# A change to a kernel

A Trainium2 kernel in Tile for eight cores. Each change is traced through the code before it is run; then its result is given, and at the end why.

## The inputs

From the reference program:

~~~python
D_MODEL = 1024
BATCH = 1
SEQ = 1024
DEPTH = 1
CHUNK = 64
D_MIX = D_MODEL
CONV_WIDTH = D_MIX // 2
CONV_GROUPS = 8
CONV_K = 3
HGRN_WIDTH = D_MIX - CONV_WIDTH
HGRN_HEADS = 4
HGRN_DK = HGRN_WIDTH // HGRN_HEADS
HGRN_DV = HGRN_WIDTH // HGRN_HEADS
N_PROJ_SLOTS = 7
PROJ_WIDTH = 3 * CONV_WIDTH + 4 * HGRN_WIDTH
MEM_LEN = 256
XATTN_HEADS = 4
XATTN_HEAD_DIM = D_MODEL // XATTN_HEADS
N_GROUPS = 4
EXPERTS_PER_GROUP = 4
N_EXPERTS = N_GROUPS * EXPERTS_PER_GROUP
TOPK_IN_GROUP = 2
D_EXPERT = D_MODEL // 2
EPS = 1e-6
kernel_name = "hymba_conv_hgrn2_xattn_hiermoe_block"
_drawn_inputs = setup_float32
def setup_float32(seed: int = 0) -> dict:
    key = jax.random.key(0)
    ks = jax.random.split(key, 24)
    f32 = jnp.float32
    def nrm(k, shape, scale):
        return jax.random.normal(k, shape, f32) * scale
    def gain(k, shape):
        return 1.0 + 0.02 * jax.random.normal(k, shape, f32)
    return {
        "x": jax.random.normal(ks[0], (BATCH, SEQ, D_MODEL), f32),
        "mem": jax.random.normal(ks[1], (BATCH, MEM_LEN, D_MODEL), f32),
        "mix_norm": gain(ks[2], (DEPTH, D_MODEL)),
        "w_in": nrm(ks[3], (DEPTH, D_MODEL, PROJ_WIDTH), D_MODEL ** -0.5),
        "conv_w": nrm(ks[4], (DEPTH, CONV_K, CONV_WIDTH), CONV_K ** -0.5),
        "hgrn_lb": jax.random.normal(ks[5], (DEPTH + 1, HGRN_WIDTH), f32),
        "hgrn_norm": gain(ks[6], (DEPTH, HGRN_WIDTH)),
        "w_out": nrm(ks[7], (DEPTH, D_MIX, D_MODEL), D_MIX ** -0.5),
        "xattn_norm": gain(ks[8], (DEPTH, D_MODEL)),
        "mem_norm": gain(ks[9], (DEPTH, D_MODEL)),
        "w_q": nrm(ks[10], (DEPTH, D_MODEL, D_MODEL), D_MODEL ** -0.5),
        "w_kv": nrm(ks[11], (DEPTH, D_MODEL, 2 * D_MODEL), D_MODEL ** -0.5),
        "w_o": nrm(ks[12], (DEPTH, D_MODEL, D_MODEL), D_MODEL ** -0.5),
        "ffn_norm": gain(ks[13], (DEPTH, D_MODEL)),
        "w_group": nrm(ks[14], (DEPTH, D_MODEL, N_GROUPS), D_MODEL ** -0.5),
        "b_group": nrm(ks[15], (DEPTH, N_GROUPS), 0.01),
        "w_expert": nrm(ks[16], (DEPTH, D_MODEL, N_EXPERTS), D_MODEL ** -0.5),
        "b_expert": nrm(ks[17], (DEPTH, N_EXPERTS), 0.01),
        "w_gate": nrm(ks[18], (DEPTH, N_EXPERTS, D_MODEL, D_EXPERT), D_MODEL ** -0.5),
        "w_up": nrm(ks[19], (DEPTH, N_EXPERTS, D_MODEL, D_EXPERT), D_MODEL ** -0.5),
        "w_down": nrm(ks[20], (DEPTH, N_EXPERTS, D_EXPERT, D_MODEL), D_EXPERT ** -0.5),
        "final_norm": gain(ks[21], (D_MODEL,)),
    }
def setup_float32(seed=0):
    import zlib
    import numpy as np
    out = dict(_drawn_inputs(seed))
    spreads = {}
    factors = {'hgrn_norm': 3.512,
     'xattn_norm': 7.599,
     'mem_norm': 8.0,
     'ffn_norm': 2.733,
     'b_group': 64.0,
     'b_expert': 24.082,
     'final_norm': 7.539}
    for name, (base, spread) in spreads.items():
        noise = np.random.default_rng([zlib.crc32(name.encode()), seed]).standard_normal(out[name].shape)
        drawn = base * np.exp(spread * noise) if base else spread * noise
        out[name] = __import__('jax').numpy.asarray(drawn.astype(out[name].dtype))
    for name, factor in factors.items():
        out[name] = (out[name] * factor).astype(out[name].dtype)
    return out
def setup_inputs():
    return {k: jnp.asarray(v).astype(jnp.bfloat16) for k, v in setup_float32(0).items()}
~~~

## The kernel

This version passes the check below.

~~~python
import numpy as np
import concourse.bass as bass
from concourse import mybir
BF = mybir.dt.bfloat16
FH = mybir.dt.float16
F32 = mybir.dt.float32
ALU = mybir.AluOpType
ACT = mybir.ActivationFunctionType
AX = mybir.AxisListType
GROUP = [list(range(8))]
CORES = ("core_a", "core_b", "hbm")
EPS = 1e-6
CAP = 32
TAGS = {
    "t4": "memT0 memT1 h1T EA memin mf0 mf1 h1f hid sil og xs0 xs1 ys0 ys1 x1 x2",
    "t2": "ez uu ff lbt lb oml EDq EDk Xq Xk sg ccs cva wo wq wqT of lbr",
    "t1": "kk kT qT qs vv ks X1 X2 X3 qe ssend yb EL disp wdisp wtmp wdT hnr idf",
    "hx": "h1 h1l h2 h3 h3n cvt mh00 mh01 mh10 mh11 gv vw h2T h3T pe pT yT",
    "xys": "lfh qw",
}
TAG_BUFS = {"t4": 8, "t2": 8, "t1": 10, "hx": 4, "xys": 1}
def input_shard_spec():
    return {
        "x": (None, CORES, None),
        "w_q": (None, "hbm", ("core_a", "core_b")),
        "w_o": (None, ("core_a", "core_b"), "hbm"),
        "w_gate": (None, CORES, None, None),
        "w_up": (None, CORES, None, None),
        "w_down": (None, CORES, None, None),
    }
def _decay_matrices():
    u = np.arange(128)[:, None]
    t = np.arange(128)[None, :]
    mats = []
    for blk in (128, 64, 32):
        base = (t // blk) * blk
        mid = base + blk // 2
        late = t >= mid
        q = late & (u >= mid) & (u <= t)
        k = (~late) & (u > t) & (u < mid)
        mats.append((q | k).astype(np.float16))
    mats.append((u <= t).astype(np.float16))
    m = (t // 16) * 16 + 7
    d = ((u > m) & (u <= t)).astype(np.float16) - ((u > t) & (u <= m)).astype(np.float16)
    mats.append(d)
    mats.append((u > t).astype(np.float16))
    mats.append((u < t).astype(np.float16))
    mats.append(np.eye(128, dtype=np.float16))
    s32 = np.arange(128)[:, None] % 32
    t32 = np.arange(32)[None, :]
    mats.append((s32 <= t32).astype(np.float16))
    return np.concatenate(mats, axis=1)
def _core_table():
    tab = np.zeros((8, 16), np.float32)
    for c in range(8):
        tab[c, :c] = 1.0
        if c:
            tab[c, 8 + c - 1] = 1.0
    return tab
def kernel(tc, ins, outs):
    nc = tc.nc
    out = outs[0]
    pid = nc.partition_id()
    head = nc.snap(pid // 2) if hasattr(nc, "snap") else pid // 2
    consts = nc.inline_tensor(_decay_matrices(), "cmats")
    coretab = nc.inline_tensor(_core_table(), "coretab")
    E = mybir.EngineType
    with tc.tile_pool(name="sb", bufs=1) as sb, tc.tile_pool(name="wp", bufs=7) as wp, tc.tile_pool(
        name="ps", bufs=6, space=bass.MemoryType.PSUM
    ) as psp:
        tags = {}
        for tag, names in TAGS.items():
            for n in names.split():
                tags[n] = tag
        def T(shape, dt, name):
            if name in tags:
                return sb.tile(shape, dt, name=name, tag=tags[name], bufs=TAG_BUFS[tags[name]])
            return sb.tile(shape, dt, name=name)
        def PS(dt=F32):
            return psp.tile([128, 512 if dt == F32 else 1024], dt, name="ps", tag="ps", bufs=6)
        def RES(name):
            return psp.tile([128, 512], F32, name=name, tag="res", bufs=2)
        blall = T([128, 8, 4], F32, "blall")
        Sall = T([128, 8, 512], FH, "Sall")
        uall = T([128, 8, 8], FH, "uall")
        Gall = [T([128, 8, 512], FH, "Gall%d" % i) for i in range(2)]
        VWall = T([128, 8, 1024], FH, "VWall")
        xrecv = [T([128, 8, 256], FH, "xrecv%d" % i) for i in range(2)]
        yrecv = [T([128, 2, 1024], FH, "yrecv%d" % e) for e in range(2)]
        oall = VWall[:].bitcast(BF)
        DEP = mybir.DependencyInfo(mybir.DependencyClass.Sync, mybir.DependencyReason.DATA)
        chain = []
        def big(dst, src, behind=None):
            d = nc.sync.dma_start(out=dst, in_=src)
            if behind is not None:
                tc.add_manual_dep(d.ins, behind.name, DEP, reason="leave the queues to the send")
            if len(chain) >= 3:
                tc.add_manual_dep(d.ins, chain[-3].ins.name, DEP, reason="pace the weight loads")
            chain.append(d)
            return d
        V = nc.vector
        A = nc.scalar
        P = nc.gpsimd
        with tc.manual_schedule(engines={E.PE, E.Activation, E.DVE, E.Pool, E.SP}), tc.collective(
            replica_groups=GROUP,
            shared_outs=[t[:] for t in (blall, Sall, uall, *Gall, VWall, *xrecv, *yrecv)],
            sems=11,
        ) as cc:
            sb_, ss_, su_, sg0, sg1, sv_, sx0, sx1, sy0, sy1, so_ = cc.sems
            def last():
                t = cc.last_trigger
                return t.ins if hasattr(t, "ins") else t
            def bcast(dst, src, sem, pat="R p f -> S p R f", kind="repeat", after=None):
                cc.remote_dma_broadcast_einops(dst, src, remote_sem=sem, **{kind: pat})
                if after is not None:
                    tc.add_manual_dep(last(), after.ins.name, DEP, reason="send behind the weight loads")
                cc.wait_inc(sem, 16, acquire=[dst])
            A.preload_act_table_set("natural_log_exp_and_others")
            xin = T([128, 1024], BF, "xin")
            nc.sync.dma_start(out=xin[:], in_=ins["x"][0])
            rows = {}
            def row(i, n):
                s = ins[n][0:1, :] if len(ins[n].shape) == 2 else ins[n][:].unsqueeze(0)
                rows[i] = sb.tile([128, 1024], BF, name="row%d" % i, tag="row", bufs=3)
                nc.sync.dma_start(out=rows[i][:], in_=s.broadcast_to([128, 1024]))
            row(0, "mix_norm")
            cm = T([128, 8 * 128 + 32], FH, "cm")
            nc.sync.dma_start(out=cm[:], in_=consts[:, :])
            ident = cm[:, 896:1024]
            mask32 = cm[:, 1024:1056]
            win = ins["w_in"][0].rearrange("(k p) c -> p k c", p=128)
            W = {}
            def load_slot(nm, s):
                W[nm] = wp.tile([128, 8, 512], BF, name="w_" + nm, tag="wbig")
                for i in range(2):
                    big(W[nm][:, i * 4 : i * 4 + 4, :], win[:, i * 4 : i * 4 + 4, s * 512 : (s + 1) * 512])
            load_slot("hf", 4)
            lbr = T([128, 2, 512], BF, "lbr")
            for i in range(2):
                nc.sync.dma_start(out=lbr[:, i, :], in_=ins["hgrn_lb"][i : i + 1, :].broadcast_to([128, 512]))
            load_slot("hq", 3)
            load_slot("hi", 5)
            memin = T([128, 2, 1024], BF, "memin")
            big(memin[:], ins["mem"][0].rearrange("(a p) d -> p a d", p=128))
            row(1, "mem_norm")
            wkv = wp.tile([128, 2, 8, 256], BF, name="wkv", tag="wbig")
            kvsrc = ins["w_kv"][0].rearrange("(k p) c -> p k c", p=128)
            big(wkv[:, 0], kvsrc[:, :, bass.ds(head * 256, 256)])
            wq = T([128, 4, 256], BF, "wq")
            big(wq[:], ins["w_q"][0].rearrange("(k p) c -> p k c", p=128))
            load_slot("cc", 1)
            load_slot("cx", 2)
            load_slot("hg", 6)
            hnr = T([128, 512], BF, "hnr")
            nc.sync.dma_start(out=hnr[:], in_=ins["hgrn_norm"][0:1, :].broadcast_to([128, 512]))
            row(2, "xattn_norm")
            cwr = T([12, 128], BF, "cwr")
            nc.sync.dma_start(out=cwr[:], in_=ins["conv_w"][0].rearrange("j (a c) -> (j a) c", c=128))
            load_slot("cb", 0)
            big(wkv[:, 1], kvsrc[:, :, bass.ds(head * 256 + 1024, 256)])
            wo = T([128, 2, 512], BF, "wo")
            big(wo[:], ins["w_o"][0].rearrange("(k p) c -> p k c", p=128))
            wout = [wp.tile([128, 4, 1024], BF, name="wout%d" % i, tag="wbig") for i in range(2)]
            wosrc = ins["w_out"][0].rearrange("(k p) c -> p k c", p=128)
            for i in range(4):
                if i == 3:
                    wlast = chain[-1]
                big(wout[i // 2][:, 2 * (i % 2) : 2 * (i % 2) + 2, :], wosrc[:, 2 * i : 2 * i + 2, :])
            msk = T([128, 16], F32, "msk")
            P.dma_start(out=msk[:], in_=coretab[bass.ds(pid, 1), :].broadcast_to([128, 16]))
            epsb = T([128, 2], F32, "epsb")
            V.memset(epsb[:, 0:1], EPS)
            V.memset(epsb[:, 1:2], 1.0)
            one = epsb[:, 1:2]
            Amat = T([128, 4, 128], FH, "Amat")
            V.memset(Amat[:], 0.0)
            zero = Amat[:].rearrange("p h t -> p (h t)")
            iot = T([128, CAP], F32, "iot")
            P.iota(iot[:], pattern=[[1, CAP]], base=-1000, channel_multiplier=0, allow_small_or_imprecise_dtypes=True)
            ident_bf = T([128, 128], BF, "ident_bf")
            P.tensor_copy(ident_bf[:], ident)
            junk = T([128, 1024], BF, "junk")
            idf = T([128, 128], F32, "idf")
            P.tensor_copy(idf[:], ident)
            MM = nc.tensor.matmul
            def warm(p, n):
                for _ in range(n):
                    MM(p[:], lhsT=zero[:, 0:128], rhs=zero, start=True, stop=True)
            def rstd(src, nm):
                ss = T([128, 1], F32, "ss_" + nm)
                A.activation(junk[:], src, ACT.Square, accum_out=ss[:])
                rs = T([128, 1], F32, "rs_" + nm)
                A.activation(rs[:], ss[:], ACT.Ln, scale=1.0 / 1024, bias=epsb[:, 0:1])
                A.activation(rs[:], rs[:], ACT.Exp, scale=-0.5)
                return ss, rs
            def scaled(src, rs, gi, dst, hh):
                sl = slice(hh * 512, hh * 512 + 512)
                V.scalar_tensor_tensor(dst[:, sl], src[:, sl], rs[:], rows[gi][:, sl], ALU.mult, ALU.mult)
            def tposes(src, n, idn=None, dt=FH):
                pt = PS(dt)
                for k in range(n):
                    nc.tensor.transpose(pt[:, k * 128 : (k + 1) * 128], src(k), ident if idn is None else idn)
                return pt
            def v4(pt, a=0, b=4):
                return pt[:, a * 128 : b * 128].rearrange("p (a b) -> p a b", b=128)
            def evac8(pt, dst, n=8):
                half = n // 2
                A.activation(dst(0, half), v4(pt, 0, half), ACT.Copy)
                V.tensor_copy(dst(half, n), v4(pt, half, n))
            h1f = T([128, 1024], F32, "h1f")
            h1 = T([128, 1024], FH, "h1")
            h1l = T([128, 1024], FH, "h1l")
            h1T = T([128, 2, 8, 128], FH, "h1T")
            pw = PS()
            warm(pw, 9)
            ss1, rs1 = rstd(xin[:], "n1")
            for hh in range(2):
                sl = slice(hh * 512, hh * 512 + 512)
                scaled(xin, rs1, 0, h1f, hh)
                A.activation(h1[:, sl], h1f[:, sl], ACT.Copy)
            for hh in range(2):
                sl = slice(hh * 512, hh * 512 + 512)
                V.tensor_tensor(h1l[:, sl], h1f[:, sl], h1[:, sl], ALU.subtract)
            pt0 = tposes(lambda k: h1[:, k * 128 : (k + 1) * 128], 8)
            pt1 = tposes(lambda k: h1l[:, k * 128 : (k + 1) * 128], 8)
            evac8(pt0, lambda a, b: h1T[:, 0, a:b, :])
            evac8(pt1, lambda a, b: h1T[:, 1, a:b, :])
            rr = T([128, 1], F32, "rr")
            irr = T([128, 2], F32, "irr")
            A.activation(rr[:], ss1[:], ACT.Ln, scale=1.0 / 1024, bias=one)
            A.activation(irr[:, 0:1], rr[:], ACT.Exp, scale=0.5)
            A.activation(rr[:], rr[:], ACT.Exp, scale=-0.5)
            lbt = T([128, 512], F32, "lbt")
            lb = T([128, 512], F32, "lb")
            oml = T([128, 512], F32, "oml")
            V.tensor_tensor(lbt[:], lbr[:, 1, :], lbr[:, 0, :], ALU.subtract)
            V.tensor_scalar(lbt[:], lbt[:], 43.0, None, ALU.min)
            A.activation(lbt[:], lbt[:], ACT.Exp)
            A.activation(lbt[:], lbt[:], ACT.Ln, bias=one)
            A.activation(lb[:], lbt[:], ACT.Exp, scale=-1.0)
            V.tensor_scalar(oml[:], lb[:], -1.0, 1.0, ALU.mult, ALU.add)
            V.tensor_scalar(irr[:, 1:2], irr[:, 0:1], 1.0 / 16, None, ALU.mult)
            def proj(nm, n=2, p=None):
                p = PS() if p is None else p
                for i in range(n):
                    for k in range(8):
                        MM(p[:], lhsT=h1T[:, i, k, :], rhs=W[nm][:, k, :],
                           start=(i == 0 and k == 0), stop=(i == n - 1 and k == 7))
                return p
            zf = proj("hf")
            zq = proj("hq")
            zv = proj("hi", 1)
            ez = T([128, 512], F32, "ez")
            uu = T([128, 512], F32, "uu")
            ff = T([128, 512], F32, "ff")
            V.tensor_scalar(ez[:], zf[:], -43.0, None, ALU.max)
            A.activation(ez[:], ez[:], ACT.Exp, scale=-1.0)
            A.activation(ez[:], ez[:], ACT.Ln, bias=one)
            A.activation(ez[:], ez[:], ACT.Exp, scale=-1.0)
            qs = T([128, 512], FH, "qs")
            V.tensor_copy(qs[:], zq[:])
            V.tensor_tensor(uu[:], oml[:], ez[:], ALU.mult)
            V.tensor_tensor(ff[:], uu[:], lb[:], ALU.add)
            kk = T([128, 512], FH, "kk")
            P.tensor_tensor(kk[:], oml[:], uu[:], ALU.subtract)
            A.activation(ff[:], ff[:], ACT.Ln)
            rsm = [rstd(memin[:, 0, :], "m0")[1]]
            lfh = T([128, 2, 512], FH, "lfh")
            V.tensor_copy(lfh[:, 0, :], ff[:])
            V.tensor_tensor(lfh[:, 1, :], ff[:], lfh[:, 0, :], ALU.subtract)
            vv = T([128, 512], FH, "vv")
            A.activation(vv[:], zv[:], ACT.Copy)
            memT = [T([128, 8, 256], FH, "memT0")]
            mf, mh = [], []
            def mem_scale(a):
                mf.append(T([128, 1024], F32, "mf%d" % a))
                mh.append([T([128, 1024], FH, "mh%d0" % a)])
                for hh in range(2):
                    sl = slice(hh * 512, hh * 512 + 512)
                    scaled(memin[:, a, :], rsm[a], 1, mf[a], hh)
                    A.activation(mh[a][0][:, sl], mf[a][:, sl], ACT.Copy)
            def mem_tpose(a, lo):
                pt = tposes(lambda k: mh[a][lo][:, k * 128 : (k + 1) * 128], 8)
                V.tensor_copy(memT[lo][:, :, a * 128 : a * 128 + 128], v4(pt, 0, 8))
            EA = T([128, 4, 512], FH, "EA")
            blast = T([128, 4], F32, "blast")
            def decay(h):
                pa = PS()
                for i in range(2):
                    MM(pa[:], lhsT=lfh[:, i, h * 128 : h * 128 + 128], rhs=cm[:, 0:512],
                       start=(i == 0), stop=(i == 1))
                V.tensor_copy(blast[:, h : h + 1], pa[:, 511:512])
                A.activation(EA[:, h, :], pa[:], ACT.Exp)
            def projT(nm, p=None):
                p = PS() if p is None else p
                for a in range(4):
                    for k in range(8):
                        MM(p[:, a * 128 : a * 128 + 128], lhsT=W[nm][:, k, a * 128 : a * 128 + 128],
                           rhs=h1T[:, 0, k, :], start=(k == 0), stop=(k == 7))
                return p
            pl = PS()
            for i in range(2):
                MM(pl[:], lhsT=cm[:, 640:768], rhs=lfh[:, i, :], start=(i == 0), stop=(i == 1))
            EL = T([128, 512], FH, "EL")
            A.activation(EL[:], pl[:], ACT.Exp)
            mem_scale(0)
            ks = T([128, 512], FH, "ks")
            V.tensor_tensor(ks[:], kk[:], EL[:], ALU.mult)
            rsm.append(rstd(memin[:, 1, :], "m1")[1])
            ptq = tposes(lambda k: qs[:, k * 128 : (k + 1) * 128], 4)
            ptk = tposes(lambda k: kk[:, k * 128 : (k + 1) * 128], 4)
            qT = T([128, 4, 128], FH, "qT")
            V.tensor_copy(qT[:], v4(ptq))
            kT = T([128, 4, 128], FH, "kT")
            V.tensor_copy(kT[:], v4(ptk))
            pst = PS()
            for h in range(4):
                MM(pst[:, h * 128 : h * 128 + 128], lhsT=ks[:, h * 128 : h * 128 + 128],
                   rhs=vv[:, h * 128 : h * 128 + 128], start=True, stop=True)
            ssend = T([128, 512], FH, "ssend")
            V.tensor_copy(ssend[:], pst[:])
            bcast(Sall[:], ssend[:], ss_)
            mem_tpose(0, 0)
            for h in range(4):
                decay(h)
            bcast(blall[:], blast[:], sb_)
            mem_scale(1)
            pd = PS()
            for h in range(4):
                for i in range(2):
                    MM(pd[:, h * 128 : h * 128 + 128], lhsT=lfh[:, i, h * 128 : h * 128 + 128],
                       rhs=cm[:, 512:640], start=(i == 0), stop=(i == 1))
            EDq = T([128, 512], F32, "EDq")
            EDk = T([128, 512], F32, "EDk")
            A.activation(EDq[:], pd[:], ACT.Exp)
            A.activation(EDk[:], pd[:], ACT.Exp, scale=-1.0)
            wqT = T([128, 2, 4, 128], BF, "wqT")
            ptw = PS(BF)
            for et in range(2):
                for dtile in range(4):
                    i = et * 4 + dtile
                    nc.tensor.transpose(ptw[:, i * 128 : i * 128 + 128], wq[:, dtile, et * 128 : et * 128 + 128], ident_bf[:])
            A.activation(wqT[:].rearrange("p a b c -> p (a b c)"), ptw[:], ACT.Copy)
            mem_tpose(1, 0)
            pcc = projT("cc")
            ccs = T([128, 512], F32, "ccs")
            A.activation(ccs[:], pcc[:], ACT.Copy)
            kvT = T([128, 2, 2, 256], FH, "kvT")
            def kvproj(i):
                p = PS()
                nlo = 1
                for et in range(2):
                    for lo in range(nlo):
                        for k in range(8):
                            MM(p[:, et * 256 : et * 256 + 256], lhsT=wkv[:, i, k, et * 128 : et * 128 + 128],
                               rhs=memT[lo][:, k, :], start=(lo == 0 and k == 0), stop=(lo == nlo - 1 and k == 7))
                hi = kvT[:, i].rearrange("p a b -> p (a b)")
                A.activation(hi, p[:], ACT.Copy)
            X = [T([128, 4, 128], FH, "X%d" % (i + 1)) for i in range(3)]
            for lv, blk in enumerate((128, 64, 32)):
                hb = blk // 2
                e4 = EA[:, :, lv * 128 : lv * 128 + 128].rearrange("p h (b t) -> p h b t", t=blk)
                x4 = X[lv][:].rearrange("p h (b t) -> p h b t", t=blk)
                k4 = kT[:].rearrange("p h (b t) -> p h b t", t=blk)
                q4 = qT[:].rearrange("p h (b t) -> p h b t", t=blk)
                V.tensor_tensor(x4[:, :, :, 0:hb], k4[:, :, :, 0:hb], e4[:, :, :, 0:hb], ALU.mult)
                V.tensor_tensor(x4[:, :, :, hb:blk], q4[:, :, :, hb:blk], e4[:, :, :, hb:blk], ALU.mult)
            Xq = T([128, 4, 128], F32, "Xq")
            Xk = T([128, 4, 128], F32, "Xk")
            P.tensor_tensor(Xk[:], kT[:], EDk[:].rearrange("p (h t) -> p h t", h=4), ALU.mult)
            V.tensor_tensor(Xq[:], qT[:], EDq[:].rearrange("p (h t) -> p h t", h=4), ALU.mult)
            qe = T([128, 4, 128], FH, "qe")
            V.tensor_tensor(qe[:], qT[:], EA[:, :, 384:512], ALU.mult)
            wj = T([128, 8, 4], F32, "wj")
            bm = T([128, 8, 4], F32, "bm")
            wjh = T([128, 5, 4], FH, "wjh")
            mskb = msk[:, 0:8].unsqueeze(2).to_broadcast([128, 8, 4])
            P.tensor_tensor(bm[:], blall[:], mskb, ALU.mult)
            P.memset(wj[:], 0.0)
            for j in range(5, -1, -1):
                P.tensor_tensor(wj[:, j, :], wj[:, j + 1, :], bm[:, j + 1, :], ALU.add)
            A.activation(wj[:], wj[:], ACT.Exp)
            P.tensor_tensor(wj[:], wj[:], mskb, ALU.mult)
            P.tensor_copy(wjh[:], wj[:, 0:5, :])
            kvproj(0)
            p1 = PS()
            for h in range(4):
                MM(p1[0:64, h * 64 : h * 64 + 64], lhsT=X[0][:, h, 0:64], rhs=X[0][:, h, 64:128],
                   start=True, stop=True)
            A.activation(Amat[0:64, :, 64:128], p1[0:64, 0:256].rearrange("p (h t) -> p h t", h=4), ACT.Copy)
            p2 = PS()
            for h in range(4):
                for b in range(2):
                    o = b * 64
                    MM(p2[o : o + 32, h * 32 : h * 32 + 32], lhsT=X[1][:, h, o : o + 32],
                       rhs=X[1][:, h, o + 32 : o + 64], start=True, stop=True)
            for o in (0, 64):
                A.activation(Amat[o : o + 32, :, o + 32 : o + 64],
                             p2[o : o + 32, 0:128].rearrange("p (h t) -> p h t", h=4), ACT.Copy)
            p3 = PS()
            for h in range(4):
                for b in range(4):
                    o = b * 32
                    MM(p3[o : o + 32, h * 32 : h * 32 + 32], lhsT=Xk[:, h, o : o + 32],
                       rhs=Xq[:, h, o : o + 32], start=True, stop=True)
                    MM(p3[o : o + 16, h * 32 + 16 : h * 32 + 32], lhsT=X[2][:, h, o : o + 16],
                       rhs=X[2][:, h, o + 16 : o + 32], start=True, stop=True)
            for b in range(4):
                o = b * 32
                V.tensor_tensor(
                    Amat[o : o + 32, :, o : o + 32],
                    p3[o : o + 32, 0:128].rearrange("p (h t) -> p h t", h=4),
                    mask32[o : o + 32, :].unsqueeze(1).to_broadcast([32, 4, 32]), ALU.mult)
            pcx = projT("cx")
            uT = T([128, 4, 130], F32, "uT")
            P.memset(uT[:, :, 0:2], 0.0)
            V.tensor_tensor(uT[:, :, 2:130], ccs[:].rearrange("p (a t) -> p a t", a=4),
                            pcx[:].rearrange("p (a t) -> p a t", a=4), ALU.mult)
            uh = T([128, 8], FH, "uh")
            V.tensor_copy(uh[:].rearrange("p (a t) -> p a t", a=4), uT[:, :, 128:130])
            bcast(uall[:], uh[:], su_)
            pcw = PS(BF)
            nc.tensor.transpose(pcw[:, 0:12], cwr[:], ident_bf[0:12, 0:12])
            cw = T([128, 12], F32, "cw")
            V.tensor_copy(cw[:], pcw[:, 0:12])
            cva = T([128, 4, 128], F32, "cva")
            cvt = T([128, 4, 128], F32, "cvt")
            P.tensor_tensor(cva[:], uT[:, :, 0:128], cw[:, 0:4].unsqueeze(2).to_broadcast([128, 4, 128]), ALU.mult)
            for j in (1, 2):
                P.tensor_tensor(cvt[:], uT[:, :, j : j + 128],
                                cw[:, 4 * j : 4 * j + 4].unsqueeze(2).to_broadcast([128, 4, 128]), ALU.mult)
                P.tensor_tensor(cva[:], cva[:], cvt[:], ALU.add)
            qw = T([128, 7, 4, 128], FH, "qw")
            for j in range(5):
                V.tensor_tensor(qw[:, j], qe[:], wjh[:, j, :].unsqueeze(2).to_broadcast([128, 4, 128]), ALU.mult)
            for j in (5, 6):
                for h in range(4):
                    A.activation(qw[:, j, h, :], qe[:, h, :], ACT.Copy, scale=wj[:, j, h : h + 1])
            gv = T([128, 1024], FH, "gv")
            for g in range(2):
                p = PS()
                for i in range(2):
                    dtile = g * 2 + i
                    for j in range(2):
                        et = j % 2
                        MM(p[:, i * 256 : i * 256 + 256], lhsT=wqT[:, et, dtile, :],
                           rhs=kvT[:, 0, et, :], start=(j == 0), stop=(j == 1))
                if g:
                    V.tensor_copy(gv[:, g * 512 : g * 512 + 512], p[:])
                else:
                    A.activation(gv[:, g * 512 : g * 512 + 512], p[:], ACT.Copy)
            for g in range(2):
                bcast(Gall[g][:], gv[:, g * 512 : g * 512 + 512], (sg0, sg1)[g], after=wlast if g == 0 else None)
            zg = proj("hg", 1, RES("zg"))
            sg = T([128, 512], F32, "sg")
            V.tensor_scalar(sg[:], zg[:], -43.0, None, ALU.max)
            A.activation(sg[:], sg[:], ACT.Exp, scale=-1.0)
            A.activation(sg[:], sg[:], ACT.Ln, bias=one)
            A.activation(sg[:], sg[:], ACT.Exp, scale=-1.0)
            V.tensor_tensor(sg[:], sg[:], hnr[:], ALU.mult)
            V.tensor_tensor(sg[:], zg[:], sg[:], ALU.mult)
            po = PS()
            for h in range(4):
                hs = slice(h * 128, h * 128 + 128)
                MM(po[:, hs], lhsT=Amat[:, h, :], rhs=vv[:, hs], start=True, stop=False)
                for j in range(7):
                    MM(po[:, hs], lhsT=qw[:, j, h, :], rhs=Sall[:, j, hs], start=False, stop=(j == 6))
            oss = T([128, 4], F32, "oss")
            ors = T([128, 4], F32, "ors")
            yb = T([128, 512], FH, "yb")
            for h in range(4):
                hs = slice(h * 128, h * 128 + 128)
                A.activation(junk[:, hs], po[:, hs], ACT.Square, accum_out=oss[:, h : h + 1])
            A.activation(ors[:], oss[:], ACT.Ln, scale=1.0 / 128, bias=epsb[:, 0:1])
            A.activation(ors[:], ors[:], ACT.Exp, scale=-0.5)
            pcb = projT("cb", RES("pcb"))
            utmp = T([128, 8, 8], F32, "utmp")
            V.tensor_tensor(utmp[:], uall[:], msk[:, 8:16].unsqueeze(2).to_broadcast([128, 8, 8]), ALU.mult)
            usel = T([128, 8], F32, "usel")
            V.tensor_reduce(usel[:], utmp[:].rearrange("p j c -> p c j"), AX.X, ALU.add)
            hal = T([128, 2, 8], F32, "hal")
            u2 = usel[:].rearrange("p (a t) -> p a t", a=4)
            V.tensor_tensor(hal[:, 0, :].rearrange("p (a t) -> p a t", a=4), u2,
                            cw[:, 0:4].unsqueeze(2).to_broadcast([128, 4, 2]), ALU.mult)
            V.tensor_tensor(hal[:, 1, 0:4].unsqueeze(2), u2[:, :, 1:2], cw[:, 4:8].unsqueeze(2), ALU.mult)
            V.tensor_tensor(cva[:, :, 0:2], cva[:, :, 0:2], hal[:, 0, :].rearrange("p (a t) -> p a t", a=4), ALU.add)
            V.tensor_tensor(cva[:, :, 0:1], cva[:, :, 0:1], hal[:, 1, 0:4].unsqueeze(2), ALU.add)
            yT = T([128, 8, 128], FH, "yT")
            V.tensor_tensor(yT[:, 0:4, :], cva[:], pcb[:].rearrange("p (a t) -> p a t", a=4), ALU.mult)
            for h in range(4):
                hs = slice(h * 128, h * 128 + 128)
                V.scalar_tensor_tensor(yb[:, hs], po[:, hs], ors[:, h : h + 1], sg[:, hs], ALU.mult, ALU.mult)
            kvproj(1)
            vw = T([128, 1024], FH, "vw")
            for mt in range(2):
                p = PS()
                for et in range(2):
                    MM(p[:], lhsT=kvT[:, 1, et, mt * 128 : mt * 128 + 128], rhs=wo[:, et, :],
                       start=(et == 0), stop=(et == 1))
                if mt:
                    V.tensor_copy(vw[:, mt * 512 : mt * 512 + 512], p[:])
                else:
                    A.activation(vw[:, mt * 512 : mt * 512 + 512], p[:], ACT.Copy)
            bcast(VWall[:], vw[:], sv_)
            vtrig = last()
            row(3, "ffn_norm")
            bias = T([128, 20], BF, "bias")
            nc.sync.dma_start(out=bias[:, 0:4], in_=ins["b_group"][0:1, :].broadcast_to([128, 4]))
            nc.sync.dma_start(out=bias[:, 4:20], in_=ins["b_expert"][0:1, :].broadcast_to([128, 16]))
            wr = T([128, 8, 20], BF, "wr")
            nc.sync.dma_start(out=wr[:, :, 0:4], in_=ins["w_group"][0].rearrange("(k p) c -> p k c", p=128))
            nc.sync.dma_start(out=wr[:, :, 4:20], in_=ins["w_expert"][0].rearrange("(k p) c -> p k c", p=128))
            wg, wu, wd = [], [], []
            nload = len(chain)
            for e in range(2):
                wg.append(wp.tile([128, 8, 512], BF, name="wg%d" % e, tag="wbig"))
                wu.append(wp.tile([128, 8, 512], BF, name="wu%d" % e, tag="wbig"))
                wd.append(wp.tile([128, 4, 1024], BF, name="wd%d" % e, tag="wbig"))
                for t, n, p in ((wg, "w_gate", 8), (wu, "w_up", 8), (wd, "w_down", 4)):
                    s = ins[n][0, e].rearrange("(k p) f -> p k f", p=128)
                    for i in range(2):
                        sl = slice(i * p // 2, (i + 1) * p // 2)
                        big(t[e][:, sl], s[:, sl], vtrig if len(chain) < nload + 1 else None)
            row(4, "final_norm")
            xr2 = [RES("xres%d" % n) for n in range(2)]
            for n in range(2):
                MM(xr2[n][:], lhsT=ident_bf[:], rhs=xin[:, n * 512 : n * 512 + 512], start=True, stop=False)
                for k in range(4):
                    MM(xr2[n][:], lhsT=yT[:, k, :], rhs=wout[0][:, k, n * 512 : n * 512 + 512], start=False, stop=False)
            pty = tposes(lambda k: yb[:, k * 128 : (k + 1) * 128], 4)
            evac8(pty, lambda a, b: yT[:, 4 + a : 4 + b, :], n=4)
            for n in range(2):
                for k in range(4):
                    MM(xr2[n][:], lhsT=yT[:, 4 + k, :], rhs=wout[1][:, k, n * 512 : n * 512 + 512], start=False, stop=(k == 3))
            def stats(nm):
                ss = T([128, 2], F32, "ss_" + nm)
                b0 = T([128, 1], F32, "b0_" + nm)
                rs = T([128, 1], F32, "rs_" + nm)
                for n in range(2):
                    A.activation(junk[:, n * 512 : n * 512 + 512], xr2[n][:], ACT.Square, accum_out=ss[:, n : n + 1])
                V.tensor_scalar(b0[:], ss[:, 0:1], 1.0 / 1024, EPS, ALU.mult, ALU.add)
                A.activation(rs[:], ss[:, 1:2], ACT.Ln, scale=1.0 / 1024, bias=b0[:, 0:1])
                A.activation(rs[:], rs[:], ACT.Exp, scale=-0.5)
                return rs
            def keep(nm):
                t = T([128, 1024], F32, nm)
                for n in range(2):
                    A.activation(t[:, n * 512 : n * 512 + 512], xr2[n][:], ACT.Copy)
                return t
            def restart(t):
                for n in range(2):
                    MM(xr2[n][:], lhsT=idf[:], rhs=t[:, n * 512 : n * 512 + 512], start=True, stop=False)
            def gained(gi, dst):
                for n in range(2):
                    sl = slice(n * 512, n * 512 + 512)
                    V.scalar_tensor_tensor(dst[:, sl], xr2[n][:], rr[:], rows[gi][:, sl], ALU.mult, ALU.mult)
            def tpose_halves(src, dst):
                for n in range(2):
                    pt = tposes(lambda k: src[:, (4 * n + k) * 128 : (4 * n + k + 1) * 128], 4)
                    evac8(pt, lambda a, b: dst[:, 4 * n + a : 4 * n + b, :], n=4)
            h2 = T([128, 1024], FH, "h2")
            gained(2, h2)
            ps_s = [PS() for g in range(2)]
            warm(ps_s[0], 4)
            rs2 = stats("n2")
            h2T = T([128, 8, 128], FH, "h2T")
            tpose_halves(h2, h2T)
            x1 = keep("x1")
            sc = T([128, 1], F32, "sc")
            nsc = T([128, 1], F32, "nsc")
            V.tensor_tensor(sc[:], rs2[:], irr[:, 1:2], ALU.mult)
            V.tensor_scalar(nsc[:], sc[:], -1.0, None, ALU.mult)
            mx = T([128, 4], F32, "mx")
            sm = T([128, 4], F32, "sm")
            rsm4 = T([128, 4], F32, "rsm4")
            pe = T([128, 4, 256], FH, "pe")
            pT = T([128, 8, 128], FH, "pT")
            Gv = [t[:].rearrange("p (h f) c -> p h f c", f=2) for t in Gall]
            VWv = VWall[:].rearrange("p (h f) c -> p h f c", f=2)
            for dh in range(2):
                for g in range(2):
                    for f in range(2):
                        for dd in range(2):
                            MM(ps_s[g][:], lhsT=h2T[:, f * 4 + 2 * dh + dd, :],
                               rhs=Gv[dh][:, 2 * g : 2 * g + 2, f, dd * 256 : dd * 256 + 256],
                               start=(dh == 0 and f == 0 and dd == 0), stop=(dh == 1 and f == 1 and dd == 1))
            restart(x1)
            for g in range(2):
                gs2 = slice(2 * g, 2 * g + 2)
                V.tensor_reduce(mx[:, gs2], ps_s[g][:].rearrange("p (h m) -> p h m", h=2), AX.X, ALU.max)
                V.tensor_scalar(mx[:, gs2], mx[:, gs2], nsc[:, 0:1], None, ALU.mult)
            for h in range(4):
                A.activation(pe[:, h, :], ps_s[h // 2][:, (h % 2) * 256 : (h % 2) * 256 + 256], ACT.Exp, scale=sc[:, 0:1],
                             bias=mx[:, h : h + 1], accum_out=sm[:, h : h + 1])
                V.reciprocal(rsm4[:, h : h + 1], sm[:, h : h + 1])
                V.tensor_scalar(pe[:, h, :], pe[:, h, :], rsm4[:, h : h + 1], None, ALU.mult)
            for g in range(2):
                pt = tposes(lambda k: pe[:, 2 * g + k // 2, (k % 2) * 128 : (k % 2) * 128 + 128], 4)
                evac8(pt, lambda a, b: pT[:, 4 * g + a : 4 * g + b, :], n=4)
                for f in range(2):
                    for hm in range(4):
                        MM(xr2[f][:], lhsT=pT[:, 4 * g + hm, :],
                           rhs=VWv[:, 2 * g + hm // 2, f, (hm % 2) * 512 : (hm % 2) * 512 + 512],
                           start=False, stop=(g == 1 and hm == 3))
            h3 = T([128, 1024], FH, "h3")
            gained(3, h3)
            pw3 = PS()
            warm(pw3, 3)
            rs3 = stats("n3")
            h3T = T([128, 8, 128], FH, "h3T")
            tpose_halves(h3, h3T)
            x2 = keep("x2")
            rs3n = T([128, 1], F32, "rs3n")
            V.tensor_tensor(rs3n[:], rs3[:], irr[:, 0:1], ALU.mult)
            pr = PS()
            for k in range(8):
                MM(pr[:, 0:20], lhsT=h3T[:, k, :], rhs=wr[:, k, :], start=(k == 0), stop=(k == 7))
            h3n = T([128, 1024], FH, "h3n")
            A.activation(h3n[:], h3[:], ACT.Copy, scale=rs3n[:, 0:1])
            lg = T([128, 20], F32, "lg")
            V.scalar_tensor_tensor(lg[:], pr[:, 0:20], rs3n[:, 0:1], bias[:], ALU.mult, ALU.add)
            pw4 = PS()
            warm(pw4, 6)
            gm = T([128, 2], F32, "gm")
            V.tensor_reduce(gm[:, 0:1], lg[:, 0:4], AX.X, ALU.max)
            oneh = T([128, 4], F32, "oneh")
            V.tensor_scalar(oneh[:], lg[:, 0:4], gm[:, 0:1], -1e30, ALU.is_lt, ALU.mult)
            em = T([128, 16], F32, "em")
            V.tensor_tensor(em[:].rearrange("p (g e) -> p g e", g=4), lg[:, 4:20].rearrange("p (g e) -> p g e", g=4),
                            oneh[:].unsqueeze(2).to_broadcast([128, 4, 4]), ALU.add)
            m8 = T([128, 8], F32, "m8")
            V.max(m8[:], em[:])
            sel = T([128, 16], FH, "sel")
            V.tensor_scalar(sel[:], em[:], m8[:, 1:2], None, ALU.is_ge)
            ppos = PS()
            MM(ppos[:, 0:16], lhsT=cm[:, 768:896], rhs=sel[:], start=True, stop=True)
            V.tensor_scalar(gm[:, 1:2], gm[:, 0:1], -1.0, None, ALU.mult)
            nm8 = T([128, 1], F32, "nm8")
            V.tensor_scalar(nm8[:], m8[:, 0:1], -1.0, None, ALU.mult)
            ge = T([128, 4], F32, "ge")
            gs = T([128, 4], F32, "gs")
            ex = T([128, 16], F32, "ex")
            A.activation(ge[:], lg[:, 0:4], ACT.Exp, bias=gm[:, 1:2], accum_out=gs[:, 0:1])
            A.activation(ex[:], em[:], ACT.Exp, bias=nm8[:])
            pos = T([128, 16], F32, "pos")
            V.scalar_tensor_tensor(pos[:], sel[:], -1000.0, ppos[:, 0:16], ALU.mult, ALU.add)
            disp = T([128, 16, CAP], FH, "disp")
            V.tensor_tensor(disp[:], pos[:].unsqueeze(2).to_broadcast([128, 16, CAP]),
                            iot[:].unsqueeze(1).to_broadcast([128, 16, CAP]), ALU.is_equal)
            for kh in range(2):
                xs = T([128, 8, 256], FH, "xs%d" % kh)
                xsv = xs[:].rearrange("p s (k c) -> p s k c", k=4)
                for k in range(4):
                    p = PS()
                    kk_ = kh * 4 + k
                    MM(p[:], lhsT=h3n[:, kk_ * 128 : kk_ * 128 + 128], rhs=disp[:].rearrange("p e c -> p (e c)"),
                       start=True, stop=True)
                    pv = p[:].rearrange("p (s c) -> p s c", s=8)
                    if k % 2:
                        V.tensor_copy(xsv[:, :, k, :], pv)
                    else:
                        A.activation(xsv[:, :, k, :], pv, ACT.Copy)
                bcast(xrecv[kh][:], xs[:], (sx0, sx1)[kh], "R p S f -> S p R f", "rearrange")
            A.preload_act_table_set("silu_and_others")
            V.tensor_tensor(ex[:], ex[:], sel[:], ALU.mult)
            V.tensor_reduce(gs[:, 1:2], ex[:], AX.X, ALU.add)
            V.tensor_tensor(gs[:, 2:3], gs[:, 0:1], gs[:, 1:2], ALU.mult)
            V.reciprocal(gs[:, 3:4], gs[:, 2:3])
            w16 = T([128, 16], F32, "w16")
            V.tensor_scalar(w16[:], ex[:], gs[:, 3:4], None, ALU.mult)
            wdisp = T([128, 16, CAP], FH, "wdisp")
            V.tensor_tensor(wdisp[:], disp[:], w16[:].unsqueeze(2).to_broadcast([128, 16, CAP]), ALU.mult)
            wdT = T([128, 4, 128], FH, "wdT")
            wdv = wdisp[:].rearrange("p (r e) (h c) -> p e h r c", e=2, h=2)
            wtmp = T([128, 4, 128], FH, "wtmp")
            for i in range(4):
                V.tensor_copy(wtmp[:, i, :].rearrange("p (r c) -> p r c", r=8), wdv[:, i // 2, i % 2])
            pt = tposes(lambda k: wtmp[:, k, :], 4)
            evac8(pt, lambda a, b: wdT[:, a:b, :], n=4)
            pw5 = PS()
            warm(pw5, 10)
            xr = [t[:].rearrange("p r (k e c) -> p r k e c", k=4, e=2) for t in xrecv]
            hid = T([128, 2, 4, 256], FH, "hid")
            sil = T([128, 2, 512], F32, "sil")
            for e in range(2):
                ys = T([128, 2, 1024], FH, "ys%d" % e)
                for fp in range(2):
                    pg = PS()
                    pu = PS()
                    for dst, wt in ((pg, wg), (pu, wu)):
                        for f2 in range(2):
                            f = fp * 2 + f2
                            for k in range(8):
                                MM(dst[:, f2 * 256 : f2 * 256 + 256].rearrange("p (h r c) -> p h r c", h=2, r=8),
                                   lhsT=wt[e][:, k, f * 128 : f * 128 + 128],
                                   rhs=xr[k // 4][:, :, k % 4, e, :].rearrange("p r (h c) -> p h r c", h=2), start=(k == 0), stop=(k == 7))
                    A.activation(sil[:, fp, :], pg[:], ACT.Silu)
                    V.tensor_tensor(hid[:, e, 2 * fp : 2 * fp + 2, :].rearrange("p a b -> p (a b)"),
                                    sil[:, fp, :], pu[:], ALU.mult)
                for ch in range(2):
                    for n in range(2):
                        p = PS()
                        for f in range(4):
                            MM(p[:], lhsT=hid[:, e, f, ch * 128 : ch * 128 + 128], rhs=wd[e][:, f, n * 512 : n * 512 + 512],
                               start=(f == 0), stop=(f == 3))
                        if n:
                            V.tensor_copy(ys[:, ch, n * 512 : n * 512 + 512], p[:])
                        else:
                            A.activation(ys[:, ch, n * 512 : n * 512 + 512], p[:], ACT.Copy)
                if e:
                    A.preload_act_table_set("natural_log_exp_and_others")
                bcast(yrecv[e][:], ys[:], (sy0, sy1)[e], "R (S a) f d -> S (R a) f d", "rearrange")
            restart(x2)
            pw6 = PS()
            for e in range(2):
                for n in range(2):
                    for i in range(2):
                        MM(xr2[n][:], lhsT=wdT[:, 2 * e + i, :], rhs=yrecv[e][:, i, n * 512 : n * 512 + 512],
                           start=False, stop=(e == 1 and i == 1))
                if e == 0:
                    warm(pw6, 6)
            og = T([128, 1024], F32, "og")
            for n in range(2):
                sl = slice(n * 512, n * 512 + 512)
                V.tensor_tensor(og[:, sl], xr2[n][:], rows[4][:, sl], ALU.mult)
            rs4 = stats("n4")
            of = T([128, 1024], BF, "of")
            V.tensor_scalar(of[:, 0:512], og[:, 0:512], rs4[:], None, ALU.mult)
            A.activation(of[:, 512:1024], og[:, 512:1024], ACT.Copy, scale=rs4[:, 0:1])
            bcast(oall, of[:], so_)
        nc.sync.dma_start(out=out[0].rearrange("(r p) d -> p r d", p=128), in_=oall)
~~~

## The check

Each version is built for the chip and then run in the instruction-level simulator with its race detector on. The run must end, and the outputs must be finite and agree with the reference within bounds. A version can fail by a data race, a semaphore race, a deadlock, NaN or inf, wrong values, a read of memory that it has not written, or a refusal by the build. The simulator fills memory that was never written with NaN and refuses most reads of bytes that still belong to an earlier tile. Tile gives a tile its slot at its first write; tiles of one tag take their slots in the order in which the code first writes them, while other ready work may be reordered; a deadlock over slots is found when the kernel is built. The race detector takes semaphore waits and drains, with what follows from them, as order. Queue order serves between TensorE's matmuls and transposes, except in the row-tile case below; on another engine it does not order a compute instruction's write after an earlier compute instruction's read, whatever the distance. It also counts as data races, when nothing orders them, two engines on one PSUM bank and 32-partition quadrant, reads included; two matmuls from different row tiles of one tiling mode into one bank and quadrant; and two Pool instructions in which different Q7 cores both read or both write the same 16 partitions, the cores being counted from each operand's start partition. A wait on an engine's compute instruction covers its earlier compute instructions. Most reads of SBUF or PSUM bytes last written under another tensor's name are refused, padding included.

## Change 1, to the kernel above

~~~diff
--- before.py
+++ after.py
@@ -14,8 +14,8 @@
 TAGS = {
     "t4": "memT0 memT1 h1T EA memin mf0 mf1 h1f hid sil og xs0 xs1 ys0 ys1 x1 x2",
     "t2": "ez uu ff lbt lb oml EDq EDk Xq Xk sg ccs cva wo wq wqT of lbr",
-    "t1": "kk kT qT qs vv ks X1 X2 X3 qe ssend yb EL disp wdisp wtmp wdT hnr idf",
-    "hx": "h1 h1l h2 h3 h3n cvt mh00 mh01 mh10 mh11 gv vw h2T h3T pe pT yT",
+    "t1": "kk kT qT qs vv ks X1 X2 X3 qe ssend yb EL silr disp wdisp wtmp wdT hnr idf",
+    "hx": "h1 h1l h2 h3 h3n cvt hidr mh00 mh01 mh10 mh11 gv vw h2T h3T pe pT yT",
     "xys": "lfh qw",
 }
 TAG_BUFS = {"t4": 8, "t2": 8, "t1": 10, "hx": 4, "xys": 1}
@@ -82,6 +82,7 @@
             return psp.tile([128, 512], F32, name=name, tag="res", bufs=2)
         blall = T([128, 8, 4], F32, "blall")
         Sall = T([128, 8, 512], FH, "Sall")
+        cnall = T([128, 8, 2], F32, "cnall")
         uall = T([128, 8, 8], FH, "uall")
         Gall = [T([128, 8, 512], FH, "Gall%d" % i) for i in range(2)]
         VWall = T([128, 8, 1024], FH, "VWall")
@@ -103,10 +104,10 @@
         P = nc.gpsimd
         with tc.manual_schedule(engines={E.PE, E.Activation, E.DVE, E.Pool, E.SP}), tc.collective(
             replica_groups=GROUP,
-            shared_outs=[t[:] for t in (blall, Sall, uall, *Gall, VWall, *xrecv, *yrecv)],
-            sems=11,
+            shared_outs=[t[:] for t in (blall, Sall, uall, *Gall, VWall, cnall, *xrecv, *yrecv)],
+            sems=18,
         ) as cc:
-            sb_, ss_, su_, sg0, sg1, sv_, sx0, sx1, sy0, sy1, so_ = cc.sems
+            sb_, ss_, su_, sg0, sg1, sv_, sx0, sx1, sy0, sy1, so_, sn_, *sf_ = cc.sems
             def last():
                 t = cc.last_trigger
                 return t.ins if hasattr(t, "ins") else t
@@ -180,6 +181,8 @@
             ident_bf = T([128, 128], BF, "ident_bf")
             P.tensor_copy(ident_bf[:], ident)
             junk = T([128, 1024], BF, "junk")
+            ones = T([128, 128], FH, "ones")
+            P.memset(ones[:], 1.0)
             idf = T([128, 128], F32, "idf")
             P.tensor_copy(idf[:], ident)
             MM = nc.tensor.matmul
@@ -634,6 +637,8 @@
             V.tensor_scalar(sel[:], em[:], m8[:, 1:2], None, ALU.is_ge)
             ppos = PS()
             MM(ppos[:, 0:16], lhsT=cm[:, 768:896], rhs=sel[:], start=True, stop=True)
+            pcn = PS()
+            MM(pcn[:, 0:16], lhsT=ones[:], rhs=sel[:], start=True, stop=True)
             V.tensor_scalar(gm[:, 1:2], gm[:, 0:1], -1.0, None, ALU.mult)
             nm8 = T([128, 1], F32, "nm8")
             V.tensor_scalar(nm8[:], m8[:, 0:1], -1.0, None, ALU.mult)
@@ -662,6 +667,10 @@
                         A.activation(xsv[:, :, k, :], pv, ACT.Copy)
                 bcast(xrecv[kh][:], xs[:], (sx0, sx1)[kh], "R p S f -> S p R f", "rearrange")
             A.preload_act_table_set("silu_and_others")
+            cnt = T([128, 2], F32, "cnt")
+            V.tensor_reduce(cnt[:, 0:1], pcn[:, 0:16], AX.X, ALU.max)
+            V.tensor_copy(cnt[:, 1:2], cnt[:, 0:1])
+            bcast(cnall[:], cnt[:], sn_)
             V.tensor_tensor(ex[:], ex[:], sel[:], ALU.mult)
             V.tensor_reduce(gs[:, 1:2], ex[:], AX.X, ALU.add)
             V.tensor_tensor(gs[:, 2:3], gs[:, 0:1], gs[:, 1:2], ALU.mult)
@@ -710,6 +719,73 @@
                 if e:
                     A.preload_act_table_set("natural_log_exp_and_others")
                 bcast(yrecv[e][:], ys[:], (sy0, sy1)[e], "R (S a) f d -> S (R a) f d", "rearrange")
+            cmx = T([128, 1], F32, "cmx")
+            V.tensor_reduce(cmx[:], cnall[:].rearrange("p r c -> p (r c)"), AX.X, ALU.max)
+            cmi = T([128, 1], mybir.dt.int32, "cmi")
+            V.tensor_copy(cmi[:], cmx[:])
+            nmax = nc.values_load(cmi[0:1, 0:1], min_val=0, max_val=128)
+            def extra_round(r):
+                A.preload_act_table_set("silu_and_others")
+                pr_ = T([128, 16], F32, "posr")
+                V.tensor_scalar(pr_[:], pos[:], float(-CAP * r), None, ALU.add)
+                d_ = T([128, 16, CAP], FH, "disp")
+                V.tensor_tensor(d_[:], pr_[:].unsqueeze(2).to_broadcast([128, 16, CAP]),
+                                iot[:].unsqueeze(1).to_broadcast([128, 16, CAP]), ALU.is_equal)
+                wd_ = T([128, 16, CAP], FH, "wdisp")
+                V.tensor_tensor(wd_[:], d_[:], w16[:].unsqueeze(2).to_broadcast([128, 16, CAP]), ALU.mult)
+                xf = Gall[0]
+                yf = (Gall[1], Sall)[r % 2]
+                x_ = T([128, 8, 512], FH, "qw")
+                xv = x_[:].rearrange("p s (k c) -> p s k c", k=8)
+                for k in range(8):
+                    p = PS()
+                    MM(p[:], lhsT=h3n[:, k * 128 : k * 128 + 128], rhs=d_[:].rearrange("p e c -> p (e c)"),
+                       start=True, stop=True)
+                    V.tensor_copy(xv[:, :, k, :], p[:].rearrange("p (s c) -> p s c", s=8))
+                bcast(xf[:], x_[:], sf_[2 * r - 2], "R p S f -> S p R f", "rearrange")
+                wt_ = T([128, 4, 128], FH, "wtmp")
+                wv_ = wd_[:].rearrange("p (r e) (h c) -> p e h r c", e=2, h=2)
+                for i in range(4):
+                    V.tensor_copy(wt_[:, i, :].rearrange("p (r c) -> p r c", r=8), wv_[:, i // 2, i % 2])
+                wdT_ = T([128, 4, 128], FH, "wdT")
+                evac8(tposes(lambda k: wt_[:, k, :], 4), lambda a, b: wdT_[:, a:b, :], n=4)
+                xr_ = xf[:].rearrange("p r (k e c) -> p r k e c", k=8, e=2)
+                y_ = T([128, 4, 1024], FH, "qw")
+                for e in range(2):
+                    hd_ = T([128, 4, 256], FH, "hidr")
+                    for f in range(4):
+                        pg = PS()
+                        pu = PS()
+                        for dst, wt in ((pg, wg), (pu, wu)):
+                            for k in range(8):
+                                MM(dst[:, 0:256].rearrange("p (h r c) -> p h r c", h=2, r=8),
+                                   lhsT=wt[e][:, k, f * 128 : f * 128 + 128],
+                                   rhs=xr_[:, :, k, e, :].rearrange("p r (h c) -> p h r c", h=2), start=(k == 0), stop=(k == 7))
+                        sl_ = T([128, 256], F32, "silr")
+                        A.activation(sl_[:], pg[:, 0:256], ACT.Silu)
+                        V.tensor_tensor(hd_[:, f, :], sl_[:], pu[:, 0:256], ALU.mult)
+                    for ch in range(2):
+                        for n in range(2):
+                            p = PS()
+                            for f in range(4):
+                                MM(p[:], lhsT=hd_[:, f, ch * 128 : ch * 128 + 128], rhs=wd[e][:, f, n * 512 : n * 512 + 512],
+                                   start=(f == 0), stop=(f == 3))
+                            V.tensor_copy(y_[:, 2 * e + ch, n * 512 : n * 512 + 512], p[:])
+                yv = yf[:].rearrange("p a b -> p (a b)").rearrange("p (f d) -> p f d", f=4)
+                bcast(yv, y_[:], sf_[2 * r - 1], "R (S a) f d -> S (R a) f d", "rearrange")
+                for n in range(2):
+                    sl = slice(n * 512, n * 512 + 512)
+                    p = PS()
+                    for i in range(4):
+                        MM(p[:], lhsT=wdT_[:, i, :], rhs=yv[:, i, sl], start=(i == 0), stop=(i == 3))
+                    V.tensor_tensor(x2[:, sl], x2[:, sl], p[:], ALU.add)
+                A.preload_act_table_set("natural_log_exp_and_others")
+            def rounds(r):
+                if r * CAP < 128:
+                    with tc.If(nmax > r * CAP):
+                        extra_round(r)
+                        rounds(r + 1)
+            rounds(1)
             restart(x2)
             pw6 = PS()
             for e in range(2):
~~~

### Trace

1. Hunks in order.
- TAGS: `silr` joins "t1", `hidr` joins "hx".
- `cnall` [128,8,2] F32 is new.
- `shared_outs` gains `cnall`; `sems` goes 11 to 18, adding `sn_` and the list `sf_`.
- `ones` [128,128] FH is filled by `P.memset`.
- `pcn`, a seventh-line user of the six "ps" banks, takes `ones`.T @ `sel`.
- `cnt` [128,2] is reduced from `pcn` and broadcast on `sn_`.
- After both `yrecv` sends: `cmx`, `cmi`, `nmax`, then three nested `tc.If` blocks. Each runs `extra_round(r)`, which reuses `Gall[0]`, `Gall[1]`, `Sall`, the "qw" slot, `x2`, and tags t1 and hx.

2. Semaphores. Twelve names are taken, so `*sf_` has 18 - 12 = 6. `r * CAP < 128` admits r = 1, 2, 3; r = 4 gives 128 < 128, false. Indices `2 * r - 2` and `2 * r - 1` run 0,1 / 2,3 / 4,5. Each semaphore is used once with a wait of 16, so no wait can be met by another round's increment.

3. PSUM. `pcn` is written after `ppos` and read at `V.tensor_reduce(cnt[:, 0:1], pcn[:, 0:16], ...)`, behind eight `p = PS()` of the dispatch loop. Could the sixth later `p` want `pcn`'s slot, whose reader sits on VectorE behind the copy of that very `p`? That would be a cycle under strict rotation. Slots come from a free pool. The old code depends on that: `idf` (t1, 10 slots) stays live from the start to `restart(x2)` while well over ten t1 tiles come and go. Five banks remain for the loop and each `p` is freed by its own copy. No cycle. `pcn` has its bank to itself, so no bank conflict with PE writes either.

4. Operands. `ones` and `sel` are both FH, and `ones` is written by Pool before the first read. Output row t of `pcn` is the count for each of 16 experts, equal on all partitions. Columns 0:16 are written before the reduce. Pool does not touch PSUM. `V.tensor_tensor(x2[:, sl], x2[:, sl], p[:], ALU.add)` has one PSUM input, within the limit the Trainium skill's PSUM page gives VectorE. `V.tensor_tensor(hd_[:, f, :], sl_[:], pu[:, 0:256], ...)` likewise.

5. Branch agreement. "R p f -> S p R f" puts every core's `cnt` into each `cnall`, 8*2 columns, all written. `cmx` is the maximum over all, so every core gets the same `nmax`, at most 128, inside `max_val=128`. All cores therefore take the same branches, and no core waits on an `sf_` semaphore that a peer skips.

6. Round selection. `pos` is prior count minus 1000 when selected; `iot` runs -1000 to -969. Round 1 compares `pos` - 32, matching positions 32..63; round 3 matches 96..127. An unselected token has `pos` >= 0, at least -96 after subtraction, so it never matches. All values are exact in fp32.

7. Shapes. `p` has 512 columns = 8 destinations x 64. `x_` is [128,8,512] = 8 x (k 8, c 64); `xr_` splits it as k 8, e 2, c 32, matching `xv`. The gate matmul writes 256 columns as h 2, r 8, c 16 from [r 8, (h c) 32]. `y_` is [128,4,1024] with index 2e+ch; `yv` views 4096 columns as 4 x 1024. `wdT_[:, i]` uses i = 2e+h with partition (r c), which matches "S (R a) f d". Each PSUM tile holds one open accumulation group at a time, so no `first_mm` clears another's bits.

8. Slots. "xys" has one buffer: `qw` 7168 B, now `x_` and `y_` at 8192 B. Is `y_` blocked for ever by `x_`? `x_`'s last reader is its own broadcast, and the first `y_` write already follows matmuls on the arrivals. The next round's `x_` follows the `y_` send. No cycle. `silr` is 1024 B like most of its t1 mates; in rounds t1 holds `idf`, outer `wdT`, and at most four round tiles plus `silr`, below 10. "hx" holds `h3n` and `hidr`, below 4.

9. Space, bytes per partition.
- t4 32768, t2 16384, t1 10240, hx 8192, xys 8192: 75776.
- wbig 57344: 133120.
- blall 128, Sall 8192, uall 128, Gall 16384, VWall 16384, xrecv 8192, yrecv 8192: 190720.
- xin 2048, rows 6144, cm 2112, Amat 1024, ident_bf 256, junk 2048, iot 128: 204480.
- kvT 2048, uT 2080, wr 320, cwr 256: 209184.
- Small tiles padded to 32 B: about 2340.
- New: ones 256, cnall 64, cnt, cmx and cmi 96, posr 64: 480.

The sum is near 212000 against 208 KiB = 212992, from the roughly 208 KiB the Trainium skill's SBUF page calls usable. About 1 KB is left: tight, but it fits on this count.

10. Remote overwrite of `Gall[0]` in round 1. Can a fast core write a slow core's `Gall[0]` while its score matmuls read it? The sender's `x_` copies sit on VectorE behind `cmx`, which waits for every core's `cnt`. A peer's `cnt` comes from `pcn`, from `sel`, from the softmax result, from those score matmuls. Ordered by waits. Readers of `Gall[1]` are covered the same way; readers of `Sall` (`po`) are earlier still.

11. Later rounds. Round 1 uses `yf = (Gall[1], Sall)[1]` = `Sall`, round 2 `Gall[1]`, round 3 `Sall`. Round 2's `x_` copies follow, on VectorE, the round 1 `x2` add. That add waits for all peers' y, and each peer's y depends on its complete reads of `Gall[0]`. So `Gall[0]` is free when overwritten. Round 3's write to a peer's `Sall` follows that peer's round 3 x, which follows its round 1 add. Closed.

12. Names and tables. `yv` is a view of the same tensor, so no foreign bytes are read. Each round preloads the silu set and restores the log/exp set, which is also active when the branch is skipped; `stats("n4")` is served on both paths. `restart(x2)` follows the conditional add to `x2`.

13. Control flow. `values_load` reads `cmi` after its VectorE write; no round touches `cmi`. Whether the builder accepts `tc.If` with remote sends inside `tc.manual_schedule` and the collective is not settled by the printed lines; nothing printed contradicts it.

14. Weighing. No certain fault was found. The riskiest new access is the remote write into `Gall[0]`, closed by `V.tensor_reduce(cmx[:], cnall[:]...)` behind the wait on `sn_`. What remains is the conditional remote sends and about 1 KB of space. The forecast is a pass.

Verdict before the run: it passes the check (chance of passing: 68 in 100).

### Result

The version deadlocked.

~~~text
concourse.bass_interp.DeadlockException: Deadlock detected!
Tile disp_1346 (needed by I-1342, BassTileConditionalBlock from kernel.py::785) is waiting for a slot of tag 't1' of pool 'sb' (bufs=10); only 2 of that tag's slots are held (by idf_210, wdT_1099), but this control-flow block can't start until as many are free as its body uses.
If the tiles on a line above must be live at the same time, raise bufs= for their tag or give some of them another tag.
Core 0, ins I-2188, InstMatmult from kernel.py::555 deadlocked waiting for instruction I-2180, InstTensorTensor from kernel.py::781 to complete in instruction I-2188
Core 0, ins I-2188, InstMatmult from kernel.py::555 deadlocked waiting for instruction I-1898, InstTensorTensor from kernel.py::781 to complete in instruction I-2188
Core 0, ins I-2188, InstMatmult from kernel.py::555 deadlocked waiting for instruction I-1342, BassTileConditionalBlock from kernel.py::785 to start in instruction I-2188
Core 0, ins I-2189, InstMatmult from kernel.py::555 deadlocked waiting for instruction I-2188, InstMatmult from kernel.py::555 to start in instruction I-2189
Core 0, ins I-2191, InstMatmult from kernel.py::794 deadlocked waiting for instruction I-2189, InstMatmult from kernel.py::555 to start in instruction I-2191
Core 0, ins I-2191, InstMatmult from kernel.py::794 deadlocked wait
~~~

## Trying a fix

The message says that the block at line 785 wants slots of 't1' (bufs=10) while `idf_210` and `wdT_1099` hold two. `restart(x2)` and the last `wdT` matmuls read those two after the block, and they wait for it: a cycle. Eight slots are free, yet each round names `disp`, `wdisp`, `wtmp`, `wdT` and eight `silr`, twelve tiles; the demand is likely capped at the ten buffers. Step 8 counted live tiles only. The same slip stands in "hx": six `hidr` over the rounds for four slots. The message is cut after that. A repair can take round tiles from a tag nothing holds across the block. "t2" qualifies: its eight 2048 B slots are idle until `of`, and it costs no space.

~~~diff
--- before.py
+++ after.py
@@ -14,7 +14,7 @@
 TAGS = {
     "t4": "memT0 memT1 h1T EA memin mf0 mf1 h1f hid sil og xs0 xs1 ys0 ys1 x1 x2",
-    "t2": "ez uu ff lbt lb oml EDq EDk Xq Xk sg ccs cva wo wq wqT of lbr",
-    "t1": "kk kT qT qs vv ks X1 X2 X3 qe ssend yb EL silr disp wdisp wtmp wdT hnr idf",
-    "hx": "h1 h1l h2 h3 h3n cvt hidr mh00 mh01 mh10 mh11 gv vw h2T h3T pe pT yT",
+    "t2": "ez uu ff lbt lb oml EDq EDk Xq Xk sg ccs cva wo wq wqT of lbr silr hidr dispr wdispr wtmpr wdTr",
+    "t1": "kk kT qT qs vv ks X1 X2 X3 qe ssend yb EL disp wdisp wtmp wdT hnr idf",
+    "hx": "h1 h1l h2 h3 h3n cvt mh00 mh01 mh10 mh11 gv vw h2T h3T pe pT yT",
     "xys": "lfh qw",
 }
@@ -729,8 +729,8 @@
                 pr_ = T([128, 16], F32, "posr")
                 V.tensor_scalar(pr_[:], pos[:], float(-CAP * r), None, ALU.add)
-                d_ = T([128, 16, CAP], FH, "disp")
+                d_ = T([128, 16, CAP], FH, "dispr")
                 V.tensor_tensor(d_[:], pr_[:].unsqueeze(2).to_broadcast([128, 16, CAP]),
                                 iot[:].unsqueeze(1).to_broadcast([128, 16, CAP]), ALU.is_equal)
-                wd_ = T([128, 16, CAP], FH, "wdisp")
+                wd_ = T([128, 16, CAP], FH, "wdispr")
                 V.tensor_tensor(wd_[:], d_[:], w16[:].unsqueeze(2).to_broadcast([128, 16, CAP]), ALU.mult)
                 xf = Gall[0]
@@ -744,9 +744,9 @@
                     V.tensor_copy(xv[:, :, k, :], p[:].rearrange("p (s c) -> p s c", s=8))
                 bcast(xf[:], x_[:], sf_[2 * r - 2], "R p S f -> S p R f", "rearrange")
-                wt_ = T([128, 4, 128], FH, "wtmp")
+                wt_ = T([128, 4, 128], FH, "wtmpr")
                 wv_ = wd_[:].rearrange("p (r e) (h c) -> p e h r c", e=2, h=2)
                 for i in range(4):
                     V.tensor_copy(wt_[:, i, :].rearrange("p (r c) -> p r c", r=8), wv_[:, i // 2, i % 2])
-                wdT_ = T([128, 4, 128], FH, "wdT")
+                wdT_ = T([128, 4, 128], FH, "wdTr")
                 evac8(tposes(lambda k: wt_[:, k, :], 4), lambda a, b: wdT_[:, a:b, :], n=4)
                 xr_ = xf[:].rearrange("p r (k e c) -> p r k e c", k=8, e=2)
~~~

With all six kinds of round tile in "t2", the block asks nothing of "t1" or "hx", and every earlier "t2" tile has its last reader before the block. At most six are live in a round, below eight. The largest, `hidr`, is 2048 B, so the space total is unchanged and still tight. The risks are the nested blocks, which need the same slots once the outer round ends, and conditional remote sends not yet exercised. Chance of passing: 66 in 100.

The patched version passed the check.

The run confirms that the build and simulation pass once the round tiles leave "t1" and "hx"; the patched version was not run on a chip. The pass does not show that any round body ran: no printed line gives `nmax`, and the kernel without the rounds passes too. The patch cures the fault for the check and gives up no part of the change. That `hidr` had to leave "hx" is not proven, and the cap on the demand was a guess. Moving the round tiles is not the only way to clear "t1": tags of their own for `idf` and the outer `wdT` would end the hold as well. They cost 1536 bytes, more than the 988 or so that the count of step 9 leaves, and `hidr` would stay beside `h3n` in "hx"; no run tried it.

## Why change 1 failed

The message gives the rule: a control-flow block starts only when as many slots of a tag are free as its body uses. A reading that fits both runs, inferred and not printed, is that a body with more tiles than its tag has slots asks for all of them. Before the change there was no `tc.If`, so each tile waited for one slot by itself and long-lived tiles of the tag did no harm.

On a chip. The build stops while the instructions are being ordered, so no program exists and nothing reaches a chip.

The trace in hindsight. Step 8 went wrong. It says "t1 holds `idf`, outer `wdT`, and at most four round tiles plus `silr`, below 10". Both held tiles are named correctly, but demand was counted by lifetime, as if the block needed at its start only the slots whose tiles are live at one time. The same habit appears in '"hx" holds `h3n` and `hidr`, below 4'; the printed part of the message does not name that tag, and no run tested it alone. There `h3n` is read last inside the block, unlike `idf` and the outer `wdT`, which the block does not use. The "qw" argument weighed only the order of uses, for six tiles in one slot. The patched version keeps them so and passes; every earlier tile of that tag has its last reader before the block.

Step 13 asked only whether sends may stand inside `tc.If`, not what a block needs in order to start. An `If` is scheduled as one discrete unit, so a user of `idf` or the outer `wdT` placed after it cannot run midway to free a slot. Step 14's pass rested on these.

To carry over. When tiles are first written in a `tc.If` body and some slots of their tag are held by earlier tiles that the block does not use and whose last reader is after it, count every tile of that tag there, Python loop trips and nested blocks included, against the slots that are left. A lifetime count is not enough. A tag with no slot held in that way, as "ps" here or "t2" in the patched version, can pass with more tiles than slots.
